# A change to a kernel

A Trainium2 kernel in raw Bass for eight cores. Each change is traced through the code before it is run; then its result is given, and at the end why.

## The inputs

From the reference program:

~~~python
D_MODEL = 2048
BATCH = 2
SEQ = 4096
DEPTH = 2
DEC_BATCH = 16
DEC_SEQ = 16
PAST_LEN = 2048
CHUNK = 64
N_MIXERS = 2
N_CONV_LAYERS = (DEPTH + 1) // 2
N_ATTN_LAYERS = DEPTH // 2
CONV_WIDTH = 31
CONV_STATE = CONV_WIDTH - 1
HEAD_DIM = 64
N_HEADS = D_MODEL // HEAD_DIM
N_KV_HEADS = N_HEADS // 8
GROUP = N_HEADS // N_KV_HEADS
QKV_DIM = (N_HEADS + 2 * N_KV_HEADS) * HEAD_DIM
WINDOW = 128
WIN_CHUNKS = WINDOW // CHUNK
BAND = WINDOW + CHUNK
N_BUCKETS = 32
MAX_DISTANCE = 128
D_FF = -(-8 * D_MODEL // (3 * 256)) * 256
EPS = 1e-6
kernel_name = "streaming_conformer_swa_sink_hybrid_step"
def setup_inputs(seed: int = 0) -> dict:
    key = jax.random.key(seed)
    ks = jax.random.split(key, 32)
    def nrm(k, shape, scale):
        return jax.random.normal(k, shape, jnp.float32) * scale
    D = D_MODEL
    return {
        "x_prompt": nrm(ks[0], (BATCH, SEQ, D), 1.0),
        "x_sample": nrm(ks[1], (DEC_BATCH, DEC_SEQ, D), 1.0),
        "c_prompt": nrm(ks[2], (BATCH, D), 1.0),
        "c_sample": nrm(ks[3], (DEC_BATCH, D), 1.0),
        "state_conv": nrm(ks[4], (N_CONV_LAYERS, DEC_BATCH, CONV_STATE, D), 0.5),
        "cache_win_k": nrm(ks[5], (N_ATTN_LAYERS, DEC_BATCH, WINDOW, N_KV_HEADS, HEAD_DIM), 1.0),
        "cache_win_v": nrm(ks[6], (N_ATTN_LAYERS, DEC_BATCH, WINDOW, N_KV_HEADS, HEAD_DIM), 1.0),
        "w_mod": nrm(ks[7], (DEPTH, D, 6 * D), 0.5 * D ** -0.5),
        "b_mod": nrm(ks[8], (DEPTH, 6 * D), 0.02),
        "norm_mix": 1.0 + nrm(ks[9], (DEPTH, D), 0.02),
        "norm_ffn": 1.0 + nrm(ks[10], (DEPTH, D), 0.02),
        "w_pw1": nrm(ks[11], (N_CONV_LAYERS, D, 2 * D), D ** -0.5),
        "b_pw1": nrm(ks[12], (N_CONV_LAYERS, 2 * D), 0.02),
        "w_dw": nrm(ks[13], (N_CONV_LAYERS, CONV_WIDTH, D), CONV_WIDTH ** -0.5),
        "b_dw": nrm(ks[14], (N_CONV_LAYERS, D), 0.02),
        "conv_ln_g": 1.0 + nrm(ks[15], (N_CONV_LAYERS, D), 0.02),
        "conv_ln_b": nrm(ks[16], (N_CONV_LAYERS, D), 0.02),
        "w_pw2": nrm(ks[17], (N_CONV_LAYERS, D, D), D ** -0.5),
        "b_pw2": nrm(ks[18], (N_CONV_LAYERS, D), 0.02),
        "w_qkv": nrm(ks[19], (N_ATTN_LAYERS, D, QKV_DIM), D ** -0.5),
        "b_qkv": nrm(ks[20], (N_ATTN_LAYERS, QKV_DIM), 0.02),
        "w_o": nrm(ks[21], (N_ATTN_LAYERS, N_HEADS * HEAD_DIM, D), (N_HEADS * HEAD_DIM) ** -0.5),
        "b_o": nrm(ks[22], (N_ATTN_LAYERS, D), 0.02),
        "attn_sinks": nrm(ks[23], (N_ATTN_LAYERS, N_HEADS), 1.0),
        "rel_bias_table": nrm(ks[24], (N_HEADS, N_BUCKETS), 0.5),
        "w_gu": nrm(ks[25], (DEPTH, D, 2 * D_FF), D ** -0.5),
        "w_down": nrm(ks[26], (DEPTH, D_FF, D), D_FF ** -0.5),
        "norm_out": 1.0 + nrm(ks[27], (D,), 0.02),
    }
~~~

## The kernel

This version passes the check below. Parts that the changes do not touch are left out, as marked.

~~~python
import numpy as np
import itertools
from collections import deque
import concourse.bass as bass
import concourse.mybir as mybir
from concourse.bass_utils import run_bass_kernel_spmd
from contextlib import ExitStack
F32 = mybir.dt.float32
BF16 = mybir.dt.bfloat16
U8 = mybir.dt.uint8
AF = mybir.ActivationFunctionType
ALU = mybir.AluOpType
D = 2048
KC = 16
DFF = 5632
NFF = 44
SEQ = 4096
NCORES = 8
EPS = 1e-6
NX = 1184
NH = 1216
NU = 1280
NHALF = 9
NQ = 1056
NKT = 1440
GRP = 8
SIZES = [8, 8, 8, 8, 4, 8]
FIRST = [0, 8, 16, 24, 32, 36]
VO = {}
# ... lines 30 to 32 left out
    VO[_n] = _o
    _o += _c
NVEC = _o
def t5_bucket_np(rel):
    nb = 16
    max_exact = 8
    ret = np.where(rel > 0, nb, 0)
    n = np.abs(rel)
    nf = np.maximum(n, 1).astype(np.float32)
    large = max_exact + (np.log(nf / max_exact) / np.float32(np.log(128 / max_exact)) * (nb - max_exact)).astype(np.int32)
    large = np.minimum(large, nb - 1)
    return ret + np.where(n < max_exact, n, large)
class Eng:
    def __init__(self, nc, eng, name, es):
        self.e = eng
        self.sem = es.enter_context(nc.semaphore(name))
        self.n = 0
        self.last = None
        self.marked = True
        self.seen = {}
    def emit(self, inst):
        self.last = inst
        self.marked = False
        return inst
    def tick(self):
        if not self.marked:
            self.n += 1
            self.last.then_inc(self.sem, 1)
            self.marked = True
        return (self.sem, self.n)
    def wait(self, *ts):
        for t in ts:
            if t is None:
                continue
            sem, v = t
            if v <= 0:
                continue
            k = id(sem)
            if self.seen.get(k, 0) >= v:
                continue
            self.e.wait_ge(sem, v)
            self.seen[k] = v
def build_nc():
    nc = bass.Bass("TRN2", target_bir_lowering=False, dynamic_dma_scratch_size=8192)
    dt_in = lambda n, s: nc.dram_tensor(n, list(s), F32, kind="ExternalInput").ap()
    dt_out = lambda n, s: nc.dram_tensor(n, list(s), F32, kind="ExternalOutput").ap()
# ... lines 79 to 106 left out
    tsc = nc.dram_tensor("tsc", [32, 16 * 257], F32)
    es = ExitStack()
    with es:
        sb = lambda n, s, d: es.enter_context(nc.sbuf_tensor(n, list(s), d))
        X = sb("X", (128, KC, NX), F32)
        HBraw = sb("HBraw", (128, KC * NH * 2), U8)
        UBraw = sb("UBraw", (128, KC * NX * 2), U8)
        RING = sb("RING", (128, NHALF * 2048), BF16)
        SCR = sb("SCR", (128, 23808), U8)
        VTs = sb("VTs", (128, NVEC), F32)
        MOD = sb("MOD", (128, 2, 96, 3), F32)
        AM = sb("AM", (128, KC, 3), F32)
        G1B = sb("G1B", (128, KC, 3), F32)
        M4 = sb("M4", (128, 32), BF16)
        ONESF = sb("ONESF", (128, 128), F32)
        ONESB = sb("ONESB", (128, 128), BF16)
        FLAG = sb("FLAG", (128, 1), F32)
        SCT = sb("SCT", (128, KC, 3), BF16)
        EPSC = sb("EPSC", (128, 1), F32)
        IDB = sb("IDB", (128, 128), BF16)
        NSK = sb("NSK", (128, 20), F32)
        MASKV = sb("MASKV", (128, 1), F32)
        NM = sb("NM", (128, 3, 4), F32)
        DEN = sb("DEN", (128, 3, 4), F32)
        RD = sb("RD", (128, 3, 4), F32)
        PB1 = sb("PB1", (128, 4, 192), BF16)
        BQ8 = sb("BQ8", (128, 16), F32)
        PSALL = es.enter_context(nc.psum_tensor("ps", [128, 4096], F32))
        PS = [PSALL[:, 512 * i:512 * i + 512] for i in range(8)]
        def carve(raw, off, shape, dtype):
            n = int(np.prod(shape[1:]))
            bs = 2 if dtype == BF16 else 4
            v = raw[:, off:off + n * bs].bitcast(dtype)
            if len(shape) == 3:
                v = v.rearrange("p (a b) -> p a b", b=shape[2])
            elif len(shape) == 4:
                v = v.rearrange("p (a b c) -> p a b c", b=shape[2], c=shape[3])
            return v
        HB = carve(HBraw, 0, (128, KC, NH), BF16)
        U = carve(UBraw, 0, (128, 2, NU), BF16)
        U4 = carve(UBraw, 5120, (128, 2, 4, NU), BF16)
        STB = carve(UBraw, 25600, (128, KC, 60), BF16)
        ZS = carve(UBraw, 0, (128, KC, NX), BF16)
        QT = carve(UBraw, 0, (128, 8, 2 * NQ), BF16)
        QTC = QT[:, :, 0:2048].rearrange("p n (c a q) -> p n c a q", a=2, q=64)
        QTS = QT[:, :, 2048:2 * NQ].rearrange("p n (b a q) -> p n b a q", a=2, q=16)
        QCH = [(0, 4), (4, 10), (10, 16)]
        ACTR = carve(UBraw, 0, (128, 16, NX), BF16)
        KVST = carve(UBraw, 33792, (128, 2, 256), F32)
        BKVB = carve(UBraw, 33792 + 2048, (128, 512), F32)
        XP = carve(SCR, 0, (128, KC, 32), F32)
        RSTD = carve(SCR, 2048, (128, NH), F32)
        T1 = carve(SCR, 6912, (128, NH), F32)
        T1B = carve(SCR, 16640, (128, NH), F32)
        SQ = carve(SCR, 11776, (128, 2, NH), BF16)
        KT = carve(SCR, 0, (128, 4, NKT), BF16)
        VTM = carve(SCR, 11520, (128, 21, 256), BF16)
        PB = [carve(SCR, 22272, (128, 4, 192), BF16), PB1[:]]
        TMPW = carve(HBraw, 0, (128, 2, 416), F32)
        PTS = carve(UBraw, 33792, (128, 2, 1024), BF16)
        UFs = carve(UBraw, 27520, (128, 2, 62), F32)
        OHS = carve(UBraw, 28160, (128, 255), F32)
        TBT = carve(UBraw, 29184, (128, 32), F32)
        TSB = carve(UBraw, 29312, (128, 256), F32)
        CTs = carve(UBraw, 30336, (128, KC, 3), F32)
        M4F = carve(UBraw, 30528, (128, 32), F32)
        Z = X
        ACCZ = carve(SCR, 0, (128, NX), F32)
        ACC2 = carve(SCR, 4736, (128, NX), F32)
        SQT = carve(SCR, 9472, (128, 2, 416), F32)
        TMP2 = carve(SCR, 17152, (128, 2, 416), F32)
        SG = carve(SCR, 20480, (128, 2, 416), F32)
        YS = carve(UBraw, 0, (128, 2, 4, 416), F32)
        DG = carve(SCR, 13568, (128, 2, 32, 32), BF16)
        SGC = carve(SCR, 17664, (128, 2, 512), F32)
        WP = carve(SCR, 21760, (128, 512), F32)
        HOLD = RING[:, 2048 * 5:2048 * 9].bitcast(F32)
        BG = HOLD[:, 0:1536].rearrange("p (b u k) -> p b u k", b=2, u=4)
        BGS = HOLD[:, 0:576].rearrange("p (u k) -> p u k", u=4)
        SS = HOLD[:, 1536:1536 + 2316].rearrange("p (b u k) -> p b u k", b=3, u=4)
        PE = Eng(nc, nc.tensor, "s_pe", es)
        ACT = Eng(nc, nc.scalar, "s_act", es)
        DVE = Eng(nc, nc.vector, "s_dve", es)
        SP = Eng(nc, nc.sync, "s_sp", es)
        POOL = Eng(nc, nc.gpsimd, "s_pool", es)
        ld_sem = es.enter_context(nc.semaphore("ld"))
        ld2_sem = es.enter_context(nc.semaphore("ld2"))
        tsc_sem = es.enter_context(nc.semaphore("tsc"))
        bg_sem = [es.enter_context(nc.semaphore(f"bg{i}")) for i in range(3)]
        st_sem = es.enter_context(nc.semaphore("st"))
        kvst_sem = [es.enter_context(nc.semaphore(f"kvst{i}")) for i in range(2)]
        uf_sem = [es.enter_context(nc.semaphore(f"uf{i}")) for i in range(2)]
        yst_sem = [es.enter_context(nc.semaphore(f"yst{i}")) for i in range(2)]
        slot_sem = [es.enter_context(nc.semaphore(f"slot{i}")) for i in range(NHALF)]
        xr_sem = [[es.enter_context(nc.semaphore(f"xr{t}_{q}")) for q in range(4)] for t in range(3)]
        cnt = {}
        def dma(engw, out, in_, sem):
            engw.e.dma_start(out=out, in_=in_).then_inc(sem, 16)
            cnt[id(sem)] = cnt.get(id(sem), 0) + 1
            return (sem, 16 * cnt[id(sem)])
        def mm(out, lhsT, rhs, start, stop, **kw):
            return PE.emit(nc.tensor.matmul(out, lhsT=lhsT, rhs=rhs, start=start, stop=stop, **kw))
        def act(out, in_, func, **kw):
            return ACT.emit(nc.scalar.activation(out=out, in_=in_, func=func, **kw))
        def barrier():
            ts = [PE.tick(), ACT.tick(), DVE.tick()]
            for e in (PE, ACT, DVE):
                e.wait(*ts)
            return ts
        plan = []
# ... lines 217 to 225 left out
        def wblock(name, src, nk):
            plan.append((name, nk, src[:, 0:nk, :], zone[0]))
        def whalves(name, src):
            plan.append((name + "a", 8, src[:, 0:8, :], zone[0]))
            plan.append((name + "b", 8, src[:, 8:16, :], zone[0]))
# ... lines 231 to 270 left out
        def ring_fill():
            while ring["next"] < len(plan):
# ... lines 273 to 287 left out
                ring["next"] += 1
        def ring_use(name):
            if plan[ring["use"]][2] is None:
                ring["use"] += 1
            i = ring["use"]
            assert plan[i][0] == name, (plan[i][0], name)
            PE.wait(ring["load"][i])
            ring["use"] += 1
            h, nk = place[i][0], plan[i][1]
            return RING[:, 2048 * h:2048 * h + 256 * nk].rearrange("p (k n) -> p k n", n=256), i
        def ring_release(i, refill=True):
            ring["free"][i] = [PE.tick()]
            if refill:
                ring_fill()
        def use_halves(name):
            (a, ai), (b, bi) = ring_use(name + "a"), ring_use(name + "b")
            return [(a, k) for k in range(8)] + [(b, k) for k in range(8)], (ai, bi)
# ... lines 305 to 329 left out
        DVE.emit(nc.vector.tensor_copy(out=M4[:], in_=M4F[:]))
        DVE.emit(nc.vector.memset(IDB[:], 0.0))
        DVE.emit(nc.vector.tensor_scalar(out=MASKV[:], in0=FLAG[:], scalar1=-1e30, scalar2=1e30, op0=ALU.mult, op1=ALU.add))
        DVE.emit(nc.vector.tensor_scalar_mul(out=NSK[:], in0=NSK[:], scalar1=-1.0))
        DVE.emit(nc.vector.tensor_scalar_mul(out=BQ8[:], in0=VTs[:, VO["bq"]:VO["bq"] + 16], scalar1=0.125))
# ... lines 335 to 341 left out
        DVE.emit(nc.vector.tensor_copy(out=TSB[0:32, 0:255], in_=PS[6][0:32, 0:255]))
        t_tsb = DVE.tick()
        barrier()
        bfree = [None] * 8
        def mod_block(li, b, bk=7):
            slot, bi = ring_use(f"mod{li}_{b}")
            bank = PS[bk]
            PE.wait(bfree[bk])
            for h in range(2):
                for k in range(KC):
                    mm(bank[:, 4 * h:4 * h + 3], slot[:, k, 128 * h:128 * h + 128], SCT[:, k, :], k == 0, k == KC - 1)
            ring_release(bi)
            DVE.wait(PE.tick())
            for h in range(2):
                n = 2 * b + h
                DVE.emit(nc.vector.tensor_scalar_add(out=MOD[:, li, n, :], in0=bank[:, 4 * h:4 * h + 3],
                                                     scalar1=VTs[:, VO["bmod"] + 96 * li + n:VO["bmod"] + 96 * li + n + 1]))
            bfree[bk] = DVE.tick()
        SEGH = [(0, 1184, 0), (1184, 1200, 1), (1200, 1216, 2)]
        def segs(lo, hi):
            out = []
            for (a, b_, bi) in [(0, 1152, 0), (1152, 1168, 1), (1168, 1184, 2)]:
                a2, b2 = max(lo, a), min(hi, b_)
                if a2 < b2:
                    out.append((a2, b2, bi))
            return out
        def rms_modulate(li, which, with_pre, part="all", banks=None):
# ... lines 369 to 384 left out
            if part != "apply":
                tp = PE.tick()
                ACT.wait(tp)
                for ti, (a, b_) in enumerate(tiles):
                    act(RSTD[:, a:b_], banks[ti][:, 0:b_ - a], AF.Sqrt, bias=EPSC[:, 0:1], scale=1.0 / D)
# ... lines 390 to 416 left out
        L0T = [(0, 384), (384, 384), (768, 416)]
# ... lines 418 to 422 left out
        def drain_behind(t=None):
            while behind and (t is None or behind[0][1] <= t):
                behind.popleft()[2]()
        def after_group(us):
            pe_groups[0] += 1
            while late and late[0][0] <= pe_groups[0]:
                late.popleft()[1]()
            credit[0] = min(credit[0] + us, 2.5)
            while behind and credit[0] >= behind[0][0]:
                credit[0] -= behind[0][0]
                behind.popleft()[2]()
        def flush_late():
            while late:
                late.popleft()[1]()
        def set_gb(bname, li, gch):
            DVE.emit(nc.vector.tensor_tensor(out=G1B[:], in0=MOD[:, li, gch:gch + 16, :],
                                             in1=VTs[:, VO[bname]:VO[bname] + 16].unsqueeze(2).to_broadcast([128, 16, 3]),
                                             op=ALU.mult))
            ACT.wait(DVE.tick())
        ep_free = [None, None]
        ep_n = [0]
        def epilogue_bias(li, n, xlo, zn, bk, tp, more=None, tmp=TMP2):
            e = ep_n[0] % 2
            ep_n[0] += 1
            ACT.wait(tp, ep_free[e])
            for (a, b_, bi) in segs(xlo, xlo + zn):
                act(tmp[:, e, a - xlo:b_ - xlo], PS[bk][:, a - xlo:b_ - xlo], AF.Identity,
                    scale=MOD[:, li, 32 + n, bi:bi + 1], bias=G1B[:, n, bi:bi + 1])
            bfree[bk] = ACT.tick()
            DVE.wait(bfree[bk], more)
            DVE.emit(nc.vector.tensor_tensor(out=X[:, n, xlo:xlo + zn], in0=X[:, n, xlo:xlo + zn],
                                             in1=tmp[:, e, 0:zn], op=ALU.add))
            ep_free[e] = DVE.tick()
            return ep_free[e]
        def epilogue_gate(li, n, xlo, zn, bk, tp):
            DVE.wait(tp)
            for (a, b_, bi) in segs(xlo, xlo + zn):
                DVE.emit(nc.vector.scalar_tensor_tensor(out=X[:, n, a:b_], in0=PS[bk][:, a - xlo:b_ - xlo],
                                                        scalar=MOD[:, li, 80 + n, bi:bi + 1], in1=X[:, n, a:b_],
                                                        op0=ALU.mult, op1=ALU.add))
            bfree[bk] = DVE.tick()
            return bfree[bk]
        class Norm:
            def __init__(self, raw, tiles, li, which, out=True):
                self.tiles, self.li, self.out = tiles, li, out
                self.rstd = carve(raw, 0, (128, NX), F32)
                self.sq = carve(raw, 4736, (128, 4, 416), BF16)
                self.tmp = carve(raw, 8064, (128, 3, 416), F32)
                self.ts = carve(raw, 13056, (128, 16, 32), F32), carve(raw, 15104, (128, 16, 32), F32)
                self.sqfree = [None] * 4
                self.tfree = [None] * 3
                self.nsq = 0
                self.nt = 0
                self.done = [0, 0, 0]
                self.hb_t = [[None] * KC for _ in range(3)]
                self.smp_t = None
                self.sh0, self.sc0 = (0, 16) if which == 0 else (48, 64)
                self.nv = (VO["nmix"] if which == 0 else VO["nffn"]) + 16 * li
                self.y_t = [None, None]
            def begin(self):
                DVE.emit(nc.vector.scalar_tensor_tensor(out=AM[:], in0=MOD[:, self.li, self.sc0:self.sc0 + 16, :], scalar=1.0,
                                                        in1=VTs[:, self.nv:self.nv + 16].unsqueeze(2).to_broadcast([128, 16, 3]),
                                                        op0=ALU.add, op1=ALU.mult))
                ACT.wait(DVE.tick())
            def square(self, n, t, tok):
                xlo, zn = self.tiles[t]
                i = self.nsq % 4
                while self.nsq - sum(self.done) >= 4:
                    late.popleft()[1]()
                self.nsq += 1
                ACT.wait(tok, self.sqfree[i])
                act(self.sq[:, i, 0:zn], X[:, n, xlo:xlo + zn], AF.Square)
                ta = ACT.tick()
                late.append((pe_groups[0] + 2, lambda: self.add(t, i, ta)))
            def add(self, t, i, ta):
                xlo, zn = self.tiles[t]
                PE.wait(ta, bfree[t])
                mm(PS[t][:, 0:zn], ONESB[:], self.sq[:, i, 0:zn], self.done[t] == 0, self.done[t] == KC - 1)
                self.sqfree[i] = PE.tick()
                self.done[t] += 1
                if self.done[t] == KC:
                    self.factors(t, self.sqfree[i])
            def factors(self, t, tp):
                xlo, zn = self.tiles[t]
                r = self.rstd[:, xlo:xlo + zn]
                ACT.wait(tp)
                act(r, PS[t][:, 0:zn], AF.Ln, bias=EPSC[:, 0:1], scale=1.0 / D)
                bfree[t] = ACT.tick()
# ... lines 511 to 548 left out
            def need(self, t, k):
                drain_behind(t)
                PE.wait(self.hb_t[t][k], self.smp_t if t == 2 else None)
            def final(self, t, q, tr):
                xlo, zn = self.tiles[t]
                i = self.nt % 2
                self.nt += 1
                DVE.wait(tr, self.y_t[i])
                for c in range(4 * q, 4 * q + 4):
                    DVE.emit(nc.vector.scalar_tensor_tensor(out=YS[:, i, c % 4, 0:zn], in0=X[:, c, xlo:xlo + zn],
                                                            scalar=VTs[:, VO["nout"] + c:VO["nout"] + c + 1],
                                                            in1=self.rstd[:, xlo:xlo + zn], op0=ALU.mult, op1=ALU.mult))
                SP.wait(DVE.tick())
                self.y_t[i] = dma(SP, yT.rearrange("(c p) t -> p c t", p=128)[:, 4 * q:4 * q + 4, xlo - 128:xlo - 128 + zn],
                                  YS[:, i, :, 0:zn], yst_sem[i])
        def tile_outer(blocks, tiles, body):
            for t in range(3):
                for slot, bi, n0 in blocks:
                    for n in (n0, n0 + 1):
                        body(slot, n, t)
                    if t == 2:
                        ring_release(bi)
# ... lines 571 to 661 left out
        DVE.emit(nc.vector.memset(U[:, :, 1276:NU], 0.0))
        tiles1 = [(0, 512), (512, 1024), (1024, NH)]
        ctiles = [(0, 384), (384, 384), (768, 416)]
        UL = NU - 24
        afree = [None, None]
        gfree = [None, None]
        sgfree = [None, None]
        uf_t = [None, None]
        cfree = [None, None, None]
        sqfree = [None, None]
        u4_t = {}
        conv_t = {}
        ncv = 0
        kk = 0
        def pw1_chunk(c):
            nonlocal kk
            cb = c % 2
            slot, bi = ring_use(f"pw1_{c}")
            for (a, b_) in tiles1:
                ncols = b_ - a
                ba, bgt = PS[kk % 2], PS[2 + kk % 2]
                PE.wait(afree[kk % 2], gfree[kk % 2])
                for k in range(KC):
                    mm(ba[:, 0:ncols], slot[:, k, 0:128], HB[:, k, a:b_], k == 0, k == KC - 1)
                tpa = PE.tick()
                for k in range(KC):
                    mm(bgt[:, 0:ncols], slot[:, k, 128:256], HB[:, k, a:b_], k == 0, k == KC - 1)
                tpg = PE.tick()
                ACT.wait(tpg, sgfree[kk % 2])
                act(SGC[:, kk % 2, 0:ncols], bgt[:, 0:ncols], AF.Sigmoid, bias=VTs[:, VO["bpg"] + c:VO["bpg"] + c + 1])
                gfree[kk % 2] = ACT.tick()
                DVE.wait(gfree[kk % 2], tpa)
                ba_s = VTs[:, VO["bpa"] + c:VO["bpa"] + c + 1]
                def glu(out, lo, hi):
                    DVE.emit(nc.vector.scalar_tensor_tensor(out=out, in0=ba[:, lo:hi], scalar=ba_s,
                                                            in1=SGC[:, kk % 2, lo:hi], op0=ALU.add, op1=ALU.mult))
                if a < 1024:
                    glu(U[:, cb, a:b_], 0, ncols)
                    if a == 512 and c == KC - 1:
                        late_shift(c)
                else:
                    glu(U[:, cb, 1024:1184], 0, 160)
                    glu(U[:, cb, 1214:1230], 160, 176)
                    glu(U[:, cb, 1260:1276], 176, 192)
                    DVE.wait(uf_t[cb])
                    glu(UFs[:, cb, 0:30], 130, 160)
                    glu(UFs[:, cb, 30:62], 160, 192)
                afree[kk % 2] = DVE.tick()
                sgfree[kk % 2] = afree[kk % 2]
                if a == 0:
                    DVE.wait(afree[kk % 2])
                    DVE.emit(nc.vector.tensor_scalar_mul(out=U[:, cb, 0:160], in0=U[:, cb, 0:160], scalar1=FLAG[:, 0:1]))
                kk += 1
            SP.wait(afree[(kk - 1) % 2])
            uf_t[cb] = dma(SP, ucT[128 * c:128 * c + 128, :], UFs[:, cb, :], uf_sem[cb])
            ring_release(bi)
        def shift_copies(c, lo, hi):
            cb = c % 2
            for j in range(4):
                for s in range(4):
                    DVE.emit(nc.vector.tensor_copy(out=U4[32 * s:32 * s + 32, cb, j, lo:hi],
                                                   in_=U[32 * j:32 * j + 32, cb, 8 * s + lo:8 * s + hi]))
        def taps(c):
            DVE.emit(nc.vector.tensor_tensor(out=DG[:, c % 2, :, :], in0=M4[:].unsqueeze(1).to_broadcast([128, 32, 32]),
                                             in1=WP[:, 32 * c:32 * c + 32].unsqueeze(2).to_broadcast([128, 32, 32]),
                                             op=ALU.mult))
        def late_shift(c):
            DVE.wait(DVE.tick(), conv_t[c - 2, 2])
            taps(c)
            shift_copies(c, 0, 1000)
        def shift_chunk(c):
            cb = c % 2
            DVE.emit(nc.vector.tensor_copy(out=U[:, cb, 1184:1276].rearrange("p (b t) -> p b t", t=46)[:, :, 0:30],
                                           in_=STB[:, c, :].rearrange("p (b t) -> p b t", t=30)))
            DVE.wait(DVE.tick(), conv_t.get((c - 2, 2)))
            if c < KC - 1:
                shift_copies(c, 0, UL)
                taps(c)
            else:
                shift_copies(c, 1000, UL)
            u4_t[c] = DVE.tick()
        def conv_chunk(c):
            PE.wait(u4_t[c])
            for t in range(3):
                conv_tile(c, t)
        def conv_tile(c, t):
            nonlocal ncv
            cb = c % 2
            for zlo, zn in (ctiles[t],):
                bank = PS[4 + t]
                PE.wait(cfree[t])
                for q in range(8):
                    for j in range(4):
                        mm(bank[32 * j:32 * j + 32, 0:384], DG[:, cb, 8 * j + q, :], U4[:, cb, j, zlo + 2 + q:zlo + 386 + q],
                           q == 0, q == 7, tile_position=(0, 32 * j))
                if zn > 384:
                    for q in range(8):
                        for j in range(4):
                            mm(bank[32 * j:32 * j + 32, 384:416], DG[:, cb, 8 * j + q, :],
                               U4[:, cb, j, 1184:1276].rearrange("p (b t) -> p b t", t=46)[:, :, q:q + 16],
                               q == 0, q == 7, tile_position=(0, 32 * j))
                conv_t[c, t] = PE.tick()
                bdw = VTs[:, VO["bdw"] + c:VO["bdw"] + c + 1]
                ACT.wait(conv_t[c, t], sqfree[ncv % 2])
                act(Z[:, c, zlo:zlo + zn], bank[:, 0:zn], AF.Identity, bias=bdw)
                act(SQT[:, ncv % 2, 0:zn], bank[:, 0:zn], AF.Square, bias=bdw)
                cfree[t] = ACT.tick()
                DVE.wait(cfree[t])
                if c == 0:
                    DVE.emit(nc.vector.tensor_copy(out=ACCZ[:, zlo:zlo + zn], in_=Z[:, c, zlo:zlo + zn]))
                    DVE.emit(nc.vector.tensor_copy(out=ACC2[:, zlo:zlo + zn], in_=SQT[:, ncv % 2, 0:zn]))
                else:
                    DVE.emit(nc.vector.tensor_tensor(out=ACCZ[:, zlo:zlo + zn], in0=ACCZ[:, zlo:zlo + zn],
                                                     in1=Z[:, c, zlo:zlo + zn], op=ALU.add))
                    DVE.emit(nc.vector.tensor_tensor(out=ACC2[:, zlo:zlo + zn], in0=ACC2[:, zlo:zlo + zn],
                                                     in1=SQT[:, ncv % 2, 0:zn], op=ALU.add))
                sqfree[ncv % 2] = DVE.tick()
                ncv += 1
        for c in range(KC):
            pw1_chunk(c)
            mod_block(0, 16 + c)
            shift_chunk(c)
            if c > 0:
                conv_chunk(c - 1)
            if c == 4:
                SP.wait(t_tsb)
# ... lines 788 to 791 left out
        ACT.wait(t_tsc)
        ap_t = {}
        rs_t = [None] * 3
        acc_t = [None] * 3
        sum_t = [None] * 3
        def stat_sums(t):
            zlo, zn = ctiles[t]
            PE.wait(acc_t[t], bfree[2 * (t % 2)], bfree[2 * (t % 2) + 1])
            mm(PS[2 * (t % 2)][:, 0:zn], ONESF[:], ACCZ[:, zlo:zlo + zn], True, True)
            mm(PS[2 * (t % 2) + 1][:, 0:zn], ONESF[:], ACC2[:, zlo:zlo + zn], True, True)
            sum_t[t] = PE.tick()
        def stat_factors(t):
            zlo, zn = ctiles[t]
            p0, p1 = PS[2 * (t % 2)][:, 0:zn], PS[2 * (t % 2) + 1][:, 0:zn]
            mean, rs, msq = ACCZ[:, zlo:zlo + zn], ACC2[:, zlo:zlo + zn], SQT[:, t % 2, 0:zn]
            DVE.wait(sum_t[t])
            DVE.emit(nc.vector.tensor_scalar_mul(out=mean, in0=p0, scalar1=1.0 / D))
            DVE.wait(DVE.tick())
            DVE.emit(nc.vector.tensor_tensor(out=msq, in0=mean, in1=mean, op=ALU.mult))
            DVE.wait(DVE.tick())
            DVE.emit(nc.vector.scalar_tensor_tensor(out=rs, in0=p1, scalar=1.0 / D, in1=msq,
                                                    op0=ALU.mult, op1=ALU.subtract))
            bfree[2 * (t % 2)] = bfree[2 * (t % 2) + 1] = DVE.tick()
            ACT.wait(DVE.tick())
            act(rs, rs, AF.Ln, bias=EPSC[:, 0:1])
            ACT.wait(ACT.tick())
            act(rs, rs, AF.Exp, scale=-0.5)
            rs_t[t] = ACT.tick()
        PE.wait(u4_t[KC - 1])
        for b in range(2):
            bfree[b], bfree[2 + b] = afree[b], gfree[b]
        for t in range(3):
            conv_tile(KC - 1, t)
            acc_t[t] = DVE.tick()
            if t > 0:
                stat_sums(t - 1)
                stat_factors(t - 1)
        stat_sums(2)
        for t in range(3):
            bfree[4 + t] = cfree[t]
        set_gb("bpw2", 0, 32)
        xr_t = {}
        def ln_apply(t, c):
            zlo, zn = L0T[t]
            z = Z[:, c, zlo:zlo + zn]
            POOL.wait(rs_t[t])
            DVE.wait(rs_t[t])
            if c % 4:
                POOL.emit(nc.gpsimd.tensor_tensor(out=z, in0=z, in1=ACCZ[:, zlo:zlo + zn], op=ALU.subtract))
                DVE.wait(POOL.tick())
            else:
                DVE.emit(nc.vector.tensor_tensor(out=z, in0=z, in1=ACCZ[:, zlo:zlo + zn], op=ALU.subtract))
                DVE.wait(DVE.tick())
            DVE.emit(nc.vector.tensor_tensor(out=z, in0=z, in1=ACC2[:, zlo:zlo + zn], op=ALU.mult))
            ACT.wait(DVE.tick())
            act(ZS[:, c, zlo:zlo + zn], z, AF.Silu, scale=VTs[:, VO["lng"] + c:VO["lng"] + c + 1],
                bias=VTs[:, VO["lnb"] + c:VO["lnb"] + c + 1])
            ap_t[t, c] = ACT.tick()
            SP.wait(ap_t[t, c])
            xr_t[t, c // 4] = dma(SP, X[:, c, zlo:zlo + zn], xv[:, c, 32 + zlo:32 + zlo + zn], xr_sem[t][c // 4])
        norm1 = Norm(SCR, L0T, 0, 1)
        ready = deque()
        def pw2_out(t, n, bk, tp):
            zlo, zn = L0T[t]
            return epilogue_bias(0, n, zlo, zn, bk, tp, xr_t[t, n // 4])
        blocks = [ring_use(f"pw2_{b}") for b in range(3)]
        waiting = []
        pk = 2
        for t, (zlo, zn) in enumerate(L0T):
            now = [(pk + n) % 8 for n in range(6)]
            pk += 6
            for c in range(KC):
                ln_apply(t, c)
                if t == 0 and c == 3:
                    stat_factors(2)
                if c < len(waiting):
                    ready.append((waiting[c][1], t - 1, pw2_out(*waiting[c])))
            for c in range(KC):
                PE.wait(ap_t[t, c])
                for n in range(6):
                    if c == 0:
                        PE.wait(bfree[now[n]])
                    mm(PS[now[n]][:, 0:zn], blocks[n // 2][0][:, c, 128 * (n % 2):128 * (n % 2) + 128],
                       ZS[:, c, zlo:zlo + zn], c == 0, c == KC - 1)
                    if c == KC - 1:
                        now[n] = (t, n, now[n], PE.tick())
            waiting = now
        for slot, bi in blocks:
            ring_release(bi)
        for args in waiting:
            ready.append((args[1], 2, pw2_out(*args)))
        norm1.begin()
        pk = 0
        def pw2_group(slot, n, t):
            nonlocal pk
            zlo, zn = L0T[t]
            bk = 3 + pk % 4
            pk += 1
            PE.wait(bfree[bk])
            for k in range(KC):
                mm(PS[bk][:, 0:zn], slot[:, k, 128 * (n % 2):128 * (n % 2) + 128], ZS[:, k, zlo:zlo + zn],
                   k == 0, k == KC - 1)
            norm1.square(n, t, pw2_out(t, n, bk, PE.tick()))
            if ready:
                norm1.square(*ready.popleft())
            after_group(1.3)
        for b in (3, 4):
            slot, bi = ring_use(f"pw2_{b}")
            for n in (2 * b, 2 * b + 1):
                for t in range(3):
                    pw2_group(slot, n, t)
            ring_release(bi)
        tile_outer([ring_use(f"pw2_{b}") + (2 * b,) for b in (5, 6, 7)], L0T, pw2_group)
        norm2 = Norm(UBraw, L0T, 1, 0)
        stage = ffn(0, L0T, norm1, norm2)
        next(stage)
        t_gate = DVE.tick()
        POOL.wait(t_gate)
# ... lines 910 to 922 left out
        def kv_bank():
            nonlocal kk
            bk = 3 + kk % 5
            kk += 1
            PE.wait(bfree[bk])
            return bk
        def kv_out(bank, rows, which, dsts):
            nonlocal so
            DVE.wait(kv_t[so % 2])
            DVE.emit(nc.vector.tensor_tensor(out=KVST[0:rows, so % 2, :], in0=bank[0:rows, 0:256],
                                             in1=BKVB[0:rows, 256 * which:256 * which + 256], op=ALU.add))
            SP.wait(DVE.tick())
            for r, dst in dsts:
                kv_t[so % 2] = dma(SP, dst, KVST[r:r + dst.shape[0], so % 2, :], kvst_sem[so % 2])
            so += 1
# ... lines 938 to 957 left out
        def v_group(hcol, rows, vs, dst=None):
# ... lines 959 to 974 left out
            after_group(1.5)
        def q_out(n, t, bk, tp):
            c0, c1 = QCH[t]
            w = 64 * (c1 - c0)
            ACT.wait(tp)
            parts = [(QTC[:, n // 2, c0:c1, n % 2, :], PS[bk][:, 0:w].rearrange("p (c q) -> p c q", q=64))]
            if t == 2:
                parts.append((QTS[:, n // 2, :, n % 2, :], PS[bk][:, w:w + 32].rearrange("p (b q) -> p b q", q=16)))
            for out, in_ in parts:
                act(out, in_, AF.Identity, scale=0.125, bias=BQ8[:, n:n + 1])
            bfree[bk] = q_t[n // 4] = ACT.tick()
        bg_t = {}
        def bias_load(g):
            for a2 in range(2):
                for par in range(2):
                    for q in range(0, 64, 16):
                        p = 64 * a2 + q
                        src = bass.AP(tsc, (8 * g + 2 * a2 + par) * 16 * 257 + 63 - q, [[256, 16], [4 * 16 * 257, 2], [1, 192]])
                        bg_t[g] = dma(SP, BG[p:p + 16, (3 - g) % 2, 2 * par:2 * par + 2, :], src, bg_sem[(3 - g) % 2])
        def bias_load_samples():
            for g in range(4):
                for a2 in range(2):
                    for par in range(2):
                        src = bass.AP(tsc, (8 * g + 2 * a2 + par) * 16 * 257 + 63, [[256, 16], [4 * 16 * 257, 2], [1, 144]])
                        p = 32 * g + 16 * a2
                        bg_t["s"] = dma(SP, BGS[p:p + 16, 2 * par:2 * par + 2, :], src, bg_sem[2])
# ... lines 1001 to 1004 left out
        def shape(i):
            g, qc = items[i]
            return (144, None) if g == "s" else (192, g)
        def sink_col(i):
            nk, g = shape(i)
            src = NSK[:, 16:20] if g is None else NSK[:, 4 * g:4 * g + 4]
            POOL.wait(tok.get(("m", i - 3)))
            POOL.emit(nc.gpsimd.tensor_copy(out=SS[:, i % 3, :, nk:nk + 1], in_=src.unsqueeze(2)))
            tok["k", i] = POOL.tick()
# ... lines 1014 to 1065 left out
        def take_pending():
            while pending:
                bk, f, args = pending.popleft()
                f(*args)
        def fill_bank():
            nonlocal fk
            bk = 6 + fk % 2
            fk += 1
            if any(p[0] == bk for p in pending):
                take_pending()
            PE.wait(bfree[bk])
            return bk
# ... lines 1078 to 1093 left out
        wo_ready = deque()
        def wo_out(n, t, bk, tp):
            xlo, zn = L1T[t]
            wo_ready.append((n, t, epilogue_bias(1, n, xlo, zn, bk, tp, None, TMPW)))
        def wo_products(rows, n, t, bank):
            c0, c1 = QCH[t]
            w = 64 * (c1 - c0)
            for k, (slot, kx) in enumerate(rows):
                mm(bank[:, 0:w], slot[:, kx, 128 * (n % 2):128 * (n % 2) + 128], QTC[:, k // 2, c0:c1, k % 2, :],
                   k == 0, k == KC - 1)
                yield k
            if t == 2:
                for k, (slot, kx) in enumerate(rows):
                    mm(bank[:, w:w + 32], slot[:, kx, 128 * (n % 2):128 * (n % 2) + 128], QTS[:, k // 2, :, k % 2, :],
                       k == 0, k == KC - 1)
# ... lines 1109 to 1126 left out
        def fill(us):
            filler[1] += us
            while filler[1] > 0:
                w = next(filler[0], "end")
                if w is None or w == "end":
                    filler[1] = 0.0
                    return
                filler[1] -= w
# ... lines 1135 to 1169 left out
        def least(i):
            nk, g = shape(i)
            b3, b2 = i % 3, 2 * (i % 2)
            DVE.wait(bfree[b2])
            if g is not None and items[i][1] < 2:
                v = SS[:, b3, :, 0:128 - 64 * items[i][1]]
                DVE.emit(nc.vector.tensor_scalar_add(out=v, in0=v, scalar1=MASKV[:, 0:1]))
                DVE.wait(DVE.tick())
            DVE.emit(nc.vector.tensor_reduce(out=NM[:, b3, :], in_=SS[:, b3, :, 0:nk + 1], axis=mybir.AxisListType.X, op=ALU.min))
            tok["b", i] = DVE.tick()
        def exps(i):
            nk, g = shape(i)
            b3 = i % 3
            ACT.wait(tok["b", i])
            for u in range(4):
                act(SS[:, b3, u, 0:nk + 1], SS[:, b3, u, 0:nk + 1], AF.Exp, scale=-1.0, bias=NM[:, b3, u:u + 1],
                    accum_out=DEN[:, b3, u:u + 1])
            tok["e", i] = ACT.tick()
        def inverse(i):
            DVE.wait(tok["e", i])
            DVE.emit(nc.vector.reciprocal(out=RD[:, i % 3, :], in_=DEN[:, i % 3, :]))
            tok["r", i] = DVE.tick()
        def probs(i):
            nk, g = shape(i)
            POOL.wait(tok["r", i], tok.get(("t", i - 2)))
            POOL.emit(nc.gpsimd.tensor_tensor(out=PB[i % 2][:, :, 0:nk], in0=SS[:, i % 3, :, 0:nk],
                                              in1=RD[:, i % 3, :].unsqueeze(2).to_broadcast([128, 4, nk]), op=ALU.mult))
            tok["m", i] = POOL.tick()
        PTB = PS[4][:, :].bitcast(BF16)
        def turned(i):
            nk, g = shape(i)
            PE.wait(tok["m", i], bfree[4])
            for u in range(4):
                for lo, hi, c in ((0, 128, 0), (64, 192, 512)) if nk == 192 else ((0, 128, 0), (128, 144, 512)):
                    PE.emit(nc.tensor.transpose(PTB[0:hi - lo, c + 128 * u:c + 128 * u + 128], PB[i % 2][:, u, lo:hi], IDB[:]))
            tok["t", i] = PE.tick()
        def turned_out(i):
            DVE.wait(tok["t", i], tok.get(("v", i - 2)))
            for rows, lo, hi in ((128, 0, 1024),) if shape(i)[0] == 192 else ((128, 0, 512), (16, 512, 1024)):
                DVE.emit(nc.vector.tensor_copy(out=PTS[0:rows, i % 2, lo:hi], in_=PTB[0:rows, lo:hi]))
            bfree[4] = tok["p", i] = DVE.tick()
        def product(i):
            nk, g = shape(i)
            x = items[i][1]
            P = PTS[:, i % 2, :]
            O = PS[5]
# ... lines 1216 to 1234 left out
        def outputs(i):
            nk, g = shape(i)
            x = items[i][1]
            if g is not None:
                out, w = QT[:, 2 * g:2 * g + 2, 128 * x:128 * x + 128], 128
            else:
                out, w = QT[:, :, 2048 + 32 * x:2080 + 32 * x], 32
            ACT.wait(tok["v", i])
            act(out, PS[5][:, 0:256].rearrange("p (n c) -> p n c", c=w), AF.Copy)
            bfree[5] = ACT.tick()
            if i >= 48 and items[i][1] in (3, 9, 15) and g is not None:
                att_t[{3: 0, 9: 1, 15: 2}[items[i][1]]] = [bfree[5]]
# ... lines 1247 to 1292 left out
        pk = 0
        def wo_group(rows, n, t):
            nonlocal pk
            xlo, zn = L1T[t]
            bk = 3 + pk % 5
            pk += 1
            PE.wait(bfree[bk])
            for k in wo_products(rows, n, t, PS[bk]):
                pass
            norm3.square(n, t, epilogue_bias(1, n, xlo, zn, bk, PE.tick()))
            if wo_ready:
                norm3.square(*wo_ready.popleft())
            after_group(1.3)
# ... lines 1306 to 1328 left out
_NC_CACHE = {}
def _host_inputs(inp):
# ... lines 1331 to 1352 left out
    bk = t5_bucket_np(rel)
# ... lines 1354 to 1359 left out
    def tile_w(W, nl):
        N = W.shape[1]
        return np.ascontiguousarray(W.reshape(nl, KC, 128, N // 256, 256).transpose(0, 3, 2, 1, 4).reshape(nl * (N // 256), 128, KC, 256))
# ... lines 1363 to 1370 left out
    shared = {
        "vecsT": vecsT, "wdwP": wdwP, "bkv": np.ascontiguousarray(b_qkv[2048:].reshape(1, 512)), "ohrel": ohrel,
        "tableT": np.ascontiguousarray(f(inp["rel_bias_table"]).T), "sinks": sinkl,
        "m4": np.tile(np.eye(32, dtype=np.float32), (4, 1)),
# ... lines 1375 to 1402 left out
def kernel(**inputs):
# ... lines 1404 to 1408 left out
    R = res.results
# ... lines 1410 to 1438 left out
~~~

## The check

Each version is built for the chip and then run in the instruction-level simulator with its race detector on. The run must end, and the outputs must be finite and agree with the reference within bounds. A version can fail by a data race, a semaphore race, a deadlock, NaN or inf, wrong values, a read of memory that it has not written, or a refusal by the build. The simulator fills memory that was never written with NaN and refuses most reads of bytes that still belong to an earlier tile.

## Change 1, to the kernel above

~~~diff
--- before.py
+++ after.py
@@ -146,7 +146,7 @@
         U = carve(UBraw, 0, (128, 2, NU), BF16)
         U4 = carve(UBraw, 5120, (128, 2, 4, NU), BF16)
         STB = carve(UBraw, 25600, (128, KC, 60), BF16)
-        ZS = carve(UBraw, 0, (128, KC, NX), BF16)
+        ZS = HB[:, :, 32:NH]
         QT = carve(UBraw, 0, (128, 8, 2 * NQ), BF16)
         QTC = QT[:, :, 0:2048].rearrange("p n (c a q) -> p n c a q", a=2, q=64)
         QTS = QT[:, :, 2048:2 * NQ].rearrange("p n (b a q) -> p n b a q", a=2, q=16)
@@ -466,9 +466,9 @@
             def __init__(self, raw, tiles, li, which, out=True):
                 self.tiles, self.li, self.out = tiles, li, out
                 self.rstd = carve(raw, 0, (128, NX), F32)
-                self.sq = carve(raw, 4736, (128, 4, 416), BF16)
-                self.tmp = carve(raw, 8064, (128, 3, 416), F32)
-                self.ts = carve(raw, 13056, (128, 16, 32), F32), carve(raw, 15104, (128, 16, 32), F32)
+                self.tmp = carve(raw, 4736, (128, 3, 416), F32)
+                self.ts = carve(raw, 9728, (128, 16, 32), F32), carve(raw, 11776, (128, 16, 32), F32)
+                self.sq = carve(raw, 13824, (128, 4, 416), BF16)
                 self.sqfree = [None] * 4
                 self.tfree = [None] * 3
                 self.nsq = 0
@@ -667,7 +667,7 @@
         gfree = [None, None]
         sgfree = [None, None]
         uf_t = [None, None]
-        cfree = [None, None, None]
+        cfree = {4: None, 5: None, 6: None}
         sqfree = [None, None]
         u4_t = {}
         conv_t = {}
@@ -729,6 +729,7 @@
             DVE.wait(DVE.tick(), conv_t[c - 2, 2])
             taps(c)
             shift_copies(c, 0, 1000)
+            u4_t["early"] = DVE.tick()
         def shift_chunk(c):
             cb = c % 2
             DVE.emit(nc.vector.tensor_copy(out=U[:, cb, 1184:1276].rearrange("p (b t) -> p b t", t=46)[:, :, 0:30],
@@ -743,45 +744,45 @@
         def conv_chunk(c):
             PE.wait(u4_t[c])
             for t in range(3):
-                conv_tile(c, t)
-        def conv_tile(c, t):
+                conv_tile(c, t, 4 + t)
+        def conv_tile(c, t, bk):
             nonlocal ncv
             cb = c % 2
-            for zlo, zn in (ctiles[t],):
-                bank = PS[4 + t]
-                PE.wait(cfree[t])
+            zlo, zn = ctiles[t]
+            bank = PS[bk]
+            PE.wait(cfree[bk])
+            for q in range(8):
+                for j in range(4):
+                    mm(bank[32 * j:32 * j + 32, 0:384], DG[:, cb, 8 * j + q, :], U4[:, cb, j, zlo + 2 + q:zlo + 386 + q],
+                       q == 0, q == 7, tile_position=(0, 32 * j))
+            if zn > 384:
                 for q in range(8):
                     for j in range(4):
-                        mm(bank[32 * j:32 * j + 32, 0:384], DG[:, cb, 8 * j + q, :], U4[:, cb, j, zlo + 2 + q:zlo + 386 + q],
+                        mm(bank[32 * j:32 * j + 32, 384:416], DG[:, cb, 8 * j + q, :],
+                           U4[:, cb, j, 1184:1276].rearrange("p (b t) -> p b t", t=46)[:, :, q:q + 16],
                            q == 0, q == 7, tile_position=(0, 32 * j))
-                if zn > 384:
-                    for q in range(8):
-                        for j in range(4):
-                            mm(bank[32 * j:32 * j + 32, 384:416], DG[:, cb, 8 * j + q, :],
-                               U4[:, cb, j, 1184:1276].rearrange("p (b t) -> p b t", t=46)[:, :, q:q + 16],
-                               q == 0, q == 7, tile_position=(0, 32 * j))
-                conv_t[c, t] = PE.tick()
-                bdw = VTs[:, VO["bdw"] + c:VO["bdw"] + c + 1]
-                ACT.wait(conv_t[c, t], sqfree[ncv % 2])
-                act(Z[:, c, zlo:zlo + zn], bank[:, 0:zn], AF.Identity, bias=bdw)
-                act(SQT[:, ncv % 2, 0:zn], bank[:, 0:zn], AF.Square, bias=bdw)
-                cfree[t] = ACT.tick()
-                DVE.wait(cfree[t])
-                if c == 0:
-                    DVE.emit(nc.vector.tensor_copy(out=ACCZ[:, zlo:zlo + zn], in_=Z[:, c, zlo:zlo + zn]))
-                    DVE.emit(nc.vector.tensor_copy(out=ACC2[:, zlo:zlo + zn], in_=SQT[:, ncv % 2, 0:zn]))
-                else:
-                    DVE.emit(nc.vector.tensor_tensor(out=ACCZ[:, zlo:zlo + zn], in0=ACCZ[:, zlo:zlo + zn],
-                                                     in1=Z[:, c, zlo:zlo + zn], op=ALU.add))
-                    DVE.emit(nc.vector.tensor_tensor(out=ACC2[:, zlo:zlo + zn], in0=ACC2[:, zlo:zlo + zn],
-                                                     in1=SQT[:, ncv % 2, 0:zn], op=ALU.add))
-                sqfree[ncv % 2] = DVE.tick()
-                ncv += 1
+            conv_t[c, t] = PE.tick()
+            bdw = VTs[:, VO["bdw"] + c:VO["bdw"] + c + 1]
+            ACT.wait(conv_t[c, t], sqfree[ncv % 2])
+            act(Z[:, c, zlo:zlo + zn], bank[:, 0:zn], AF.Identity, bias=bdw)
+            act(SQT[:, ncv % 2, 0:zn], bank[:, 0:zn], AF.Square, bias=bdw)
+            cfree[bk] = ACT.tick()
+            DVE.wait(cfree[bk], sqfree[(ncv - 1) % 2])
+            if c == 0:
+                DVE.emit(nc.vector.tensor_copy(out=ACCZ[:, zlo:zlo + zn], in_=Z[:, c, zlo:zlo + zn]))
+                DVE.emit(nc.vector.tensor_copy(out=ACC2[:, zlo:zlo + zn], in_=SQT[:, ncv % 2, 0:zn]))
+            else:
+                DVE.emit(nc.vector.tensor_tensor(out=ACCZ[:, zlo:zlo + zn], in0=ACCZ[:, zlo:zlo + zn],
+                                                 in1=Z[:, c, zlo:zlo + zn], op=ALU.add))
+                DVE.emit(nc.vector.tensor_tensor(out=ACC2[:, zlo:zlo + zn], in0=ACC2[:, zlo:zlo + zn],
+                                                 in1=SQT[:, ncv % 2, 0:zn], op=ALU.add))
+            sqfree[ncv % 2] = DVE.tick()
+            ncv += 1
         for c in range(KC):
             pw1_chunk(c)
             mod_block(0, 16 + c)
             shift_chunk(c)
-            if c > 0:
+            if 0 < c < KC - 1:
                 conv_chunk(c - 1)
             if c == 4:
                 SP.wait(t_tsb)
@@ -794,6 +795,7 @@
         rs_t = [None] * 3
         acc_t = [None] * 3
         sum_t = [None] * 3
+        xr_t = {}
         def stat_sums(t):
             zlo, zn = ctiles[t]
             PE.wait(acc_t[t], bfree[2 * (t % 2)], bfree[2 * (t % 2) + 1])
@@ -817,26 +819,12 @@
             ACT.wait(ACT.tick())
             act(rs, rs, AF.Exp, scale=-0.5)
             rs_t[t] = ACT.tick()
-        PE.wait(u4_t[KC - 1])
-        for b in range(2):
-            bfree[b], bfree[2 + b] = afree[b], gfree[b]
-        for t in range(3):
-            conv_tile(KC - 1, t)
-            acc_t[t] = DVE.tick()
-            if t > 0:
-                stat_sums(t - 1)
-                stat_factors(t - 1)
-        stat_sums(2)
-        for t in range(3):
-            bfree[4 + t] = cfree[t]
-        set_gb("bpw2", 0, 32)
-        xr_t = {}
         def ln_apply(t, c):
             zlo, zn = L0T[t]
             z = Z[:, c, zlo:zlo + zn]
             POOL.wait(rs_t[t])
             DVE.wait(rs_t[t])
-            if c % 4:
+            if c % 2:
                 POOL.emit(nc.gpsimd.tensor_tensor(out=z, in0=z, in1=ACCZ[:, zlo:zlo + zn], op=ALU.subtract))
                 DVE.wait(POOL.tick())
             else:
@@ -849,59 +837,65 @@
             ap_t[t, c] = ACT.tick()
             SP.wait(ap_t[t, c])
             xr_t[t, c // 4] = dma(SP, X[:, c, zlo:zlo + zn], xv[:, c, 32 + zlo:32 + zlo + zn], xr_sem[t][c // 4])
+        set_gb("bpw2", 0, 32)
+        PE.wait(u4_t[KC - 2])
+        for b in range(2):
+            bfree[b], bfree[2 + b] = afree[b], gfree[b]
+        cfree[7] = bfree[7]
+        bank_at = iter((4, 7, 5, 4, 6, 7))
+        for t in range(3):
+            conv_tile(KC - 2, t, next(bank_at))
+            if t == 1:
+                stat_sums(0)
+                stat_factors(0)
+            if t == 2:
+                stat_sums(1)
+                for c in range(6, 11):
+                    ln_apply(0, c)
+            PE.wait(u4_t["early" if t < 2 else KC - 1])
+            conv_tile(KC - 1, t, next(bank_at))
+            acc_t[t] = DVE.tick()
+            if t == 1:
+                for c in range(6):
+                    ln_apply(0, c)
+        stat_sums(2)
+        for c in range(11, KC):
+            ln_apply(0, c)
+        for bk in (4, 5, 6, 7):
+            bfree[bk] = cfree[bk]
         norm1 = Norm(SCR, L0T, 0, 1)
-        ready = deque()
-        def pw2_out(t, n, bk, tp):
-            zlo, zn = L0T[t]
-            return epilogue_bias(0, n, zlo, zn, bk, tp, xr_t[t, n // 4])
-        blocks = [ring_use(f"pw2_{b}") for b in range(3)]
-        waiting = []
-        pk = 2
-        for t, (zlo, zn) in enumerate(L0T):
-            now = [(pk + n) % 8 for n in range(6)]
-            pk += 6
-            for c in range(KC):
-                ln_apply(t, c)
-                if t == 0 and c == 3:
-                    stat_factors(2)
-                if c < len(waiting):
-                    ready.append((waiting[c][1], t - 1, pw2_out(*waiting[c])))
-            for c in range(KC):
-                PE.wait(ap_t[t, c])
-                for n in range(6):
-                    if c == 0:
-                        PE.wait(bfree[now[n]])
-                    mm(PS[now[n]][:, 0:zn], blocks[n // 2][0][:, c, 128 * (n % 2):128 * (n % 2) + 128],
-                       ZS[:, c, zlo:zlo + zn], c == 0, c == KC - 1)
-                    if c == KC - 1:
-                        now[n] = (t, n, now[n], PE.tick())
-            waiting = now
-        for slot, bi in blocks:
-            ring_release(bi)
-        for args in waiting:
-            ready.append((args[1], 2, pw2_out(*args)))
-        norm1.begin()
-        pk = 0
+        pk = 1
+        last = deque()
         def pw2_group(slot, n, t):
             nonlocal pk
             zlo, zn = L0T[t]
-            bk = 3 + pk % 4
+            bk = 3 + pk % 5
             pk += 1
             PE.wait(bfree[bk])
             for k in range(KC):
+                PE.wait(ap_t[t, k])
                 mm(PS[bk][:, 0:zn], slot[:, k, 128 * (n % 2):128 * (n % 2) + 128], ZS[:, k, zlo:zlo + zn],
                    k == 0, k == KC - 1)
-            norm1.square(n, t, pw2_out(t, n, bk, PE.tick()))
-            if ready:
-                norm1.square(*ready.popleft())
+            tp = PE.tick()
+            if n == 0 and t == 0:
+                stat_factors(1)
+                stat_factors(2)
+            if last:
+                norm1.square(*last.popleft())
+            if n < 8 and t < 2:
+                ln_apply(t + 1, 2 * n)
+                ln_apply(t + 1, 2 * n + 1)
+            last.append((n, t, epilogue_bias(0, n, zlo, zn, bk, tp, xr_t[t, n // 4])))
             after_group(1.3)
-        for b in (3, 4):
-            slot, bi = ring_use(f"pw2_{b}")
-            for n in (2 * b, 2 * b + 1):
-                for t in range(3):
-                    pw2_group(slot, n, t)
-            ring_release(bi)
+        tile_outer([ring_use(f"pw2_{b}") + (2 * b,) for b in range(4)], L0T, pw2_group)
+        slot, bi = ring_use("pw2_4")
+        for n in (8, 9):
+            for t in range(3):
+                pw2_group(slot, n, t)
+        ring_release(bi)
+        norm1.begin()
         tile_outer([ring_use(f"pw2_{b}") + (2 * b,) for b in (5, 6, 7)], L0T, pw2_group)
+        norm1.square(*last.popleft())
         norm2 = Norm(UBraw, L0T, 1, 0)
         stage = ffn(0, L0T, norm1, norm2)
         next(stage)
~~~

### Trace

1. The hunks, in order.
   - `ZS` moves from UBraw to `HB[:, :, 32:NH]`.
   - In `Norm`, `tmp` goes to 4736, `ts` to 9728 and 11776, `sq` to 13824.
   - `cfree` becomes a dict keyed by bank 4, 5, 6.
   - `late_shift` records `u4_t["early"]`.
   - `conv_tile` takes a bank, and DVE gains a wait on `sqfree[(ncv - 1) % 2]`.
   - The loop skips `conv_chunk(14)`.
   - `xr_t` and `set_gb` move up, and `ln_apply` alternates POOL and DVE.
   - The tail interleaves convolutions 14 and 15 over banks 4, 7, 5, 4, 6, 7, with statistics and `ln_apply(0, ·)` between.
   - pw2 becomes `tile_outer` over four blocks, then block 4, then 5 to 7. `pw2_group` rotates banks 3 to 7 and keeps one epilogue in `last`.

2. Shape of ZS: 1216 - 32 = 1184 = NX columns, so each `ZS[:, c, zlo:zlo + zn]` is in bounds. It is bf16 in SBUF, written by ScalarE and read by TensorE, which is legal for both.

3. Can ZS overwrite HB while pw1 still reads it? The last HB reads are the gate products of chunk 15. ACT executed `ACT.wait(tpg, ...)` for them, and `tpg` is ticked after the `ba` products. The Trainium skill's page on TensorE says matmuls complete in program order. The first Silu follows on the ACT queue, so this closes.

4. Can norm1 write HB over ZS still in use? The printed lines start `factors(t)` only at `self.done[t] == KC`, that is after the square of (n=15, t), whose token follows that group's matmuls.
   - ZS tile 0 holds HB columns 32..416, tile 1 416..800, tile 2 800..1216.
   - If norm1 writes columns 0..384, 384..768 and 768..1184, tile t touches only ZS tiles t and t-1. With an offset of 32 it touches tile t alone.
   - The group order of blocks 5 to 7 is tile-outer, so those ZS tiles are finished. The body of `factors` is partly left out.

5. U4 and DG in the tail. `conv_t[13, 2]` exists when `late_shift(15)` runs, since `conv_chunk(13)` is issued at c=14. Early copies cover columns 0..1000. `conv_tile(15, 0)` reads up to 386+7=393 and `conv_tile(15, 1)` up to 384+386+7=777. Tile 2 waits `u4_t[15]`. The remaining copies write from 1000 up, disjoint from the early reads. `taps(15)` precedes the early tick. Chunk 14 has the other half, cb=0.

6. Banks. 14/t0 takes bank 4 behind `cfree[4]` of chunk 13. 15/t0 takes bank 7 behind `cfree[7] = bfree[7]`, the last `mod_block` read. 14/t1 takes 5. 15/t1 takes 4 again, behind the ACT tick of 14/t0. 14/t2 takes 6, and 15/t2 takes 7 behind 15/t0. Each `PE.wait(cfree[bk])` looks up the new key, and `bfree[4..7]` inherit them. Statistics use banks 0 and 1, then 2 and 3, then 0 and 1 behind `stat_factors(0)`. No bank has two users unordered.

7. Back-to-back additions to one ACCZ tile are new: (14, t) and then (15, t) with no other tile between. Does the second read stale sums? The skill's VectorE page warns that a same-engine read after write needs a semaphore. The added `sqfree[(ncv - 1) % 2]` supplies it: 15/t0 has ncv=43 and waits the tick of 42; 15/t1 is 45 and waits 44; 15/t2 is 47 and waits 46. At ncv=0, index 1 holds None. This closes.

8. SQT is shared by `stat_factors(0)`, slot 0, with convolutions still coming. 14/t1 is ncv=44, slot 0, and DVE has read it before writing `msq`. The next slot 0 writer is ACT at ncv=46. Its `sqfree[0]` predates `msq`, yet ACT already passed `ACT.wait(DVE.tick())` before Ln, after the last read of `msq`. `stat_factors(1)` and `(2)` come after all convolutions, on DVE behind its own SQT reads.

9. Does a queue cycle arise? `stat_sums(0)` follows 14/t1 on PE and waits for DVE's 15/t0 addition, whose PE work is earlier. ACT's Ln waits on that sum, and PE continues with 15/t1. The first pw2 group needs only `ap_t[0, k]`, all issued before it, and its bank is 3+1=4. Groups n=1, 2, 3 take 5, 6, 7. n=4 takes bank 3, whose `bfree[3]` was set in the first group by `stat_factors(1)`. The first norm1 `add` comes after the first group and uses `bfree[0]` from `stat_factors(2)`.

10. `ln_apply(t + 1, 2n)` and `2n + 1` over n=0..7 give all 16 channels, for t=0 and 1, once each, before tile t+1's groups. So every `ap_t` key exists, and `xr_t[t, q]` stands at 64 when an epilogue reads it, the total of four DMAs on that semaphore. The reload follows `SP.wait(ap_t)`, the last reader of z.

11. Norm on SCR: `rstd` lies over ACCZ and `tmp` over ACC2, but both are touched only from `factors`, after n=15 of tile 0, when every `ln_apply` is behind. `sq` at 13824..17152 is written from the second group on. It clears ACC2 (ends 9472) and SQT (ends 12800), and overlaps DG, whose last readers precede the PE ticks ACT waited for. It ends where TMP2 begins, 17152. TMP2 itself overlaps the DG tail and SGC, both consumed by then.

12. Norm on UBraw (norm2): `sq` now meets ACTR slots 5 to 7 at the start of the last down stage. If the last group's slots were FIRST modulo 16 (4..11), this would clash. That mapping would also have put the old `tmp`, 8064..13056, over slot 4 while tiles 1 and 2 still read it. Alternating halves, slots 8..15 from byte 18944, fits the old layout and clears `sq`. The slot lines are in left-out ffn code.

13. `last`: each group pops the previous entry and appends its own. One remains at the end, and `norm1.square(*last.popleft())` takes it: 48 squares. `norm1.begin()` precedes any n=15 square. `set_gb` reads MOD channels 32..47, finished at c=7, and DVE waited on its own ticks since.

14. Ring: four blocks held at once need 8 of 9 halves. A skipped odd half at a wrap still fits: from half 2, pairs 2-3, 4-5, 6-7, 0-1. All earlier blocks are released before the first use. `ring_fill` is partly left out.

15. UFs: ZS no longer overwrites that staging area, so the last `ucT` stores have one conflicting writer fewer.

16. No printed line yields a fault. The riskiest new access is norm1's writing of HB under ZS, closed by `if self.done[t] == KC` together with the 32-column shift. The residual risk sits in the left-out ffn slots and ring placement. The forecast is a pass.

Verdict before the run: it passes the check (chance of passing: 83 in 100).

### Result

The version passed the check.

## Why change 1 passed

A near version failed with a data race:

~~~text
RaceCondition: Single-core race (core 0)
READ(SCR) without proper synchronization with prior op WRITE(SCR) which is DVE instruction #661, but this READ is only synchronized with DVE instructions through #660.
Prior Instruction I-6377 : DVE TensorTensor out=[dt.float32@SCR_set:[[5952, 128], [1, 384]]] in=[dt.float32@SCR_set:[[5952, 128], [1, 384]], dt.float32@X_set+16576:[[18944, 128], [1, 384]]] op=AluOpType.add 
Current Instruction I-6416 : DVE TensorTensor out=[dt.float32@SCR_set:[[5952, 128], [1, 384]]] in=[dt.float32@SCR_set:[[5952, 128], [1, 384]], dt.float32@X_set+17760:[[18944, 128], [1, 384]]] op=AluOpType.add 
~~~

From that version to this one:

~~~diff
--- before.py
+++ after.py
@@ -768,5 +768,5 @@
             act(SQT[:, ncv % 2, 0:zn], bank[:, 0:zn], AF.Square, bias=bdw)
             cfree[bk] = ACT.tick()
-            DVE.wait(cfree[bk])
+            DVE.wait(cfree[bk], sqfree[(ncv - 1) % 2])
             if c == 0:
                 DVE.emit(nc.vector.tensor_copy(out=ACCZ[:, zlo:zlo + zn], in_=Z[:, c, zlo:zlo + zn]))
@@ -865,5 +865,5 @@
             bfree[bk] = cfree[bk]
         norm1 = Norm(SCR, L0T, 0, 1)
-        pk = 0
+        pk = 1
         last = deque()
         def pw2_group(slot, n, t):
~~~

The change runs convolutions (14, t) and (15, t) back to back, so consecutive DVE groups add into the same `ACCZ` and `ACC2` columns. Through `sqfree[ncv % 2]`, ACT vouches only for the tile two back. That was enough while two additions to the same columns were three tiles apart. It is not enough now. `DVE.wait(cfree[bk], sqfree[(ncv - 1) % 2])` adds the tile just before: (15, 0) is ncv 43 and waits the tick of 42.

Without that wait the near version raced. Its message names two `ACCZ` additions of 384 columns, reading X at 16576 = 14·1184 and 17760 = 15·1184: tile 0 of chunks 14 and 15. It shows the second synchronized only through #660, not #661. The rule comes from the message. The skill's VectorE page also asks for a semaphore, but it says one intervening DVE op removed the stale read. The `ACC2` addition stands between here, so harm on a chip is open.

The other differing line, `pk = 1`, starts pw2 at bank 4. With `pk = 0` the first group takes bank 3 while `stat_sums(1)`'s result there is still unread, because `stat_factors(1)` is issued after that group. `bfree[3]` would still be the old `gfree[1]` tick. That fault is not run; the near run stopped earlier. Now bank 3 first goes to n = 4, behind the `stat_factors(1)` tick.

The trace in hindsight. The forecast was right. Step 7 decided it: it named the adjacent additions and matched the added wait to ncv 43, 45 and 47; 42 and 43 are the pair in the near version's message. Step 9 covered the other risk, bank 3 reached only at n = 4 after `stat_factors(1)` had set `bfree[3]`. Step 12 (slot mapping of the down stage) and step 14 (ring halves) rested on left-out lines and a guess; step 4 assumed norm1's output columns. The pass shows that the simulator found no fault there, but does not confirm the guessed mappings.

To carry over. When a change reorders tiles so that two in-place accumulations into the same columns become neighbours on one engine, recount how many tiles back the existing waits reach. Also check that a bank rotation's first banks hold no result whose reader is issued later.
